# A change to a kernel

A Trainium2 kernel in raw Bass. Each change is traced through the code before it is run; then its result is given, and at the end why.

## The inputs

From the reference program:

~~~python
D_MODEL = 1024
BATCH = 1
SEQ = 256
DEPTH = 2
GRID_W = 64
CTX_LEN = 256
HEAD_DIM = 64
ATT_Q_HEADS = 8
ATT_KV_HEADS = 2
ATT_WINDOW = 128
ATT_BLOCK = 128
RET_HEADS = 4
RET_CHUNK = 128
RET_K_SCALE = HEAD_DIM ** -0.5
CONV_CH = 256
CONV_WIDTH = 31
ROPE_BASE = 10000.0
ROPE_FREQS = HEAD_DIM // 4
D_ATT = ATT_Q_HEADS * HEAD_DIM
D_RET = RET_HEADS * HEAD_DIM
D_MIX = D_ATT + D_RET + CONV_CH
ATT_KV_W = ATT_KV_HEADS * HEAD_DIM
C_ATT_K = 0
C_ATT_V = C_ATT_K + ATT_KV_W
C_RET_K = C_ATT_V + ATT_KV_W
C_RET_V = C_RET_K + D_RET
KV_COLS = C_RET_V + D_RET
C_ATT_Q = KV_COLS
C_RET_Q = C_ATT_Q + D_ATT
C_RET_G = C_RET_Q + D_RET
C_CONV = C_RET_G + D_RET
IN_COLS = C_CONV + 2 * CONV_CH
D_FF = 2816
N_EXPERTS = 8
TOP_K = 2
D_FF_EXPERT = 3584
N_DENSE = (DEPTH + 1) // 2
N_MOE = DEPTH // 2
EPS = 1e-6
NEG_INF = -1e30
kernel_name = 'hybrid_parallel_heads_dit_block'
~~~

The reference program's inputs, by name, type and shape:

~~~text
x: float32 [1, 256, 1024]
c: float32 [1, 1024]
ctx: float32 [1, 256, 1024]
c_ctx: float32 [1024]
ada_w: float32 [2, 1024, 6144]
ada_b: float32 [2, 6144]
norm1_w: float32 [2, 1024]
norm2_w: float32 [2, 1024]
w_in: float32 [2, 1024, 2304]
w_out: float32 [2, 1024, 1024]
q_norm_w: float32 [2, 64]
k_norm_w: float32 [2, 64]
attn_sink: float32 [2, 8]
ret_decay_f: float32 [2, 4]
ret_decay_b: float32 [2, 4]
ret_gn_w: float32 [2, 256]
conv_w: float32 [2, 31, 256]
conv_b: float32 [2, 256]
conv_ln_w: float32 [2, 256]
conv_ln_b: float32 [2, 256]
ffn_w_gate: float32 [1, 1024, 2816]
ffn_w_up: float32 [1, 1024, 2816]
ffn_w_down: float32 [1, 2816, 1024]
router_w: float32 [1, 1024, 8]
moe_w_gate: float32 [1, 8, 1024, 3584]
moe_w_up: float32 [1, 8, 1024, 3584]
moe_w_down: float32 [1, 8, 3584, 1024]
~~~

## The kernel

This version passes the check below. Parts that the changes do not touch are left out, as marked.

~~~python
from contextlib import ExitStack
import concourse.bass as bass
from concourse import mybir
ALU = mybir.AluOpType
ACT = mybir.ActivationFunctionType
AX = mybir.AxisListType
F32 = mybir.dt.float32
F32R = mybir.dt.float32r
I32 = mybir.dt.int32
P = 128
D_MODEL, SEQ, CTX_LEN, DEPTH = 1024, 256, 256, 2
HEAD_DIM, Q_HEADS, KV_HEADS, RET_HEADS = 64, 8, 2, 4
CONV_CH, CONV_WIDTH = 256, 31
D_FF, N_EXPERTS, D_FF_EXPERT = 2816, 8, 3584
GRID_W, ROPE_BASE, WINDOW = 64, 10000.0, 128
EPS = 1e-6
KT = D_MODEL // P
TT = SEQ // P
NT = 2 * TT
C_K, C_V, C_RK, C_RV, C_Q, C_RQ, C_RG, C_CONV, IN_COLS = 0, 128, 256, 512, 768, 1280, 1536, 1792, 2304
PCOLS = C_CONV
SLICE = 512
ITEM = KT * SLICE // 2
RAW = 4
PARTS = 4
FF_TILES = D_FF // P
EF_SLICES = D_FF_EXPERT // SLICE
PAIRS = N_EXPERTS // 2
PAIR_SLICES = 2 * EF_SLICES
PAIR_ITEMS = 6 * PAIR_SLICES
# ... lines 31 to 39 stand in the diff
N_SMALL = 12
def shape_constants():
    import numpy as np
# ... lines 43 to 55 left out
    c64 = np.stack([cos, cos], axis=2).reshape(TT, P, 64)
    s64 = np.stack([-sin, sin], axis=2).reshape(TT, P, 64)
    out["cos"] = c64.transpose(1, 0, 2).reshape(P, -1)
# ... lines 59 to 80 stand in the diff
        at += a.shape[1]
    return np.concatenate([a.astype(np.float32) for a in out.values()], axis=1), places
def build(nc, io, place):
    ctx = ExitStack()
    with ctx:
        def sb(name, shape, dt=F32):
            return ctx.enter_context(nc.sbuf_tensor(name, shape, dt))
        def sem(name):
            return ctx.enter_context(nc.semaphore(name))
        def phase(*tensors):
            guards = [nc.sbuf_tensor(name, [P, n], dt) for name, n, dt in tensors]
            handles = [g.__enter__() for g in guards]
            for g in reversed(guards):
                g.__exit__(None, None, None)
            return handles
        X = sb("X", [P, NT, D_MODEL])
        nconst = place["mask"][0]
        const = sb("const", [P, nconst])
# ... lines 99 to 105 stand in the diff
        convw = sb("convw", [P, 2, CONV_WIDTH])
# ... lines 107 to 136 left out
        most = sb("most", [P, 2])
# ... lines 138 to 158 stand in the diff
            ("gap_decay", (64 - 24 - 2) * KB - (4 * CBW + 8), F32), ("decay", 8 * KB, F32), ("SC", 8 * KB, F32), ("gb", 8 * KB, F32),
            ("PT", 4 * KB, F32), ("VW", 4 * KB, F32), ("hTr", 32 * KB, F32R), ("proj", 28 * KB, F32),
            ("QK", 10 * KB, F32), ("RO", 4 * KB, F32), ("ST", 2 * KB, F32), ("mask", 4 * KB, F32))
        _, heads_t, _, hTf_t, _, xn_t = phase(
            ("gap_heads", 96 * KB, F32), ("heads", 16 * KB, F32), ("gap_hTf", 16 * KB, F32), ("hTf", 16 * KB, F32),
            ("gap_xn", 12 * KB, F32), ("xn", 16 * KB, F32))
        _, SG_t, YG_t, _, HFr_t, HF_t = phase(
            ("gap_sg", 88 * KB, F32), ("SG", 4 * KB, F32), ("YG", 4 * KB, F32), ("gap_hfr", 32 * KB, F32),
            ("HFr", 44 * KB, F32R), ("HF", 4 * KB, F32))
        _, XEr_t, HTr_t, SA_t, ACC_t, PA_t, XF_t, HE_t, SCAT_t, _, SGE_t, GBX, YS = phase(
            ("gap_e", 96 * KB, F32), ("XEr", 16 * KB, F32R), ("HTr", 8 * KB, F32R), ("SA", 8 * KB, F32),
            ("ACC", 8 * KB, F32), ("PA", 9 * KB, F32), ("XF", 4 * KB, F32), ("HE", 4 * KB, F32),
            ("SCAT", 2 * KB, F32), ("gap_e2", 9 * KB, F32), ("SGE", 4 * KB, F32), ("GBX", 4 * KB, F32), ("YS", 4 * KB, F32))
        raw = raw_t[:, :].rearrange("p (s n) -> p s n", s=RAW)
# ... lines 173 to 180 stand in the diff
        dec = decay_t[:, :]
# ... lines 182 to 187 left out
        VW = VW_t[:, :].rearrange("p (t h d e) -> p t h d e", t=TT, h=RET_HEADS, d=2)
# ... lines 189 to 199 left out
        CV = AD_t[:, 0:1024].rearrange("p (t c) -> p t c", t=NT)
# ... lines 201 to 214 left out
        XF = XF_t[:, :].rearrange("p (k s) -> p k s", k=KT)
        WR = XF_t[:, :].rearrange("p (b i s) -> p b i s", b=2, i=4)
        HE = HE_t[:, :].rearrange("p (b n) -> p b n", b=2)
        SCAT = SCAT_t[:, :].rearrange("p (b n) -> p b n", b=2)
        SGE = SGE_t[:, :].rearrange("p (b n) -> p b n", b=2)
# ... lines 220 to 228 stand in the diff
        xe_high, xe_ready = sem("gathered_parts_high"), sem("gathered_parts_ready")
        ht_hi = sem("hidden_transposed_high")
        gate_half, up_half, down_half = sem("gate_half"), sem("up_half"), sem("down_half")
        v_full, v_done = sem("vector_bank_full"), sem("vector_bank_evacuated")
        a_full, a_done = sem("scalar_bank_full"), sem("scalar_bank_evacuated")
        tables_in, x_in, c_in = sem("tables_in"), sem("x_in"), sem("c_in")
# ... lines 235 to 241 stand in the diff
        dexp_in, dexp_out = sem("decay_exponents_ready"), sem("decay_exp_ready")
# ... lines 243 to 265 left out
        tap_done, pool_tap = sem("conv_tap_done"), sem("conv_tap_done_by_gpsimd")
# ... lines 267 to 271 left out
            def after(s, n=1):
                seen[s] = seen.get(s, 0) + n
                eng.wait_ge(s, seen[s])
# ... lines 275 to 277 left out
            def step(ins):
                n[0] += 1
                ins.then_inc(s, 1)
                eng.wait_ge(s, n[0])
# ... lines 282 to 284 left out
        def cols(w, a, b, k0=0, k1=KT):
            return w[k0 * P:k1 * P, a:b].rearrange("(k p) n -> p k n", p=P)
        IN_SLICES = [(C_Q, C_RQ), (0, 384), (384, 768), (C_RQ, C_CONV), (C_CONV, IN_COLS)]
        HALVES = ((0, KT // 2), (KT // 2, KT))
# ... lines 289 to 334 stand in the diff
            order += [("down", 0, g - 1), ("down", 1, g - 1)] if g else []
# ... lines 336 to 345 left out
        last_use = {}
        job = {}
        @block.tensor
        def _(pe):
# ... lines 350 to 372 left out
            def next_item():
                n = n_i[0]
                n_i[0] += 1
                _, k, width, _, s = items[n]
                pe.wait_ge(lo_ready, n + 1)
                hi, lo = (parts[:, s, i, 0:k * width].rearrange("p (k n) -> p k n", k=k) for i in range(2))
                return n, hi, lo
            def part_used(n, mm):
                n_u[0] += 1
                mm.then_inc(slot_used, 1)
                last_use[n] = (slot_used, n_u[0])
            def three(out, st, mv, start, stop):
                nc.tensor.matmul(out, st[0], mv[0], start=start, stop=False)
                nc.tensor.matmul(out, st[0], mv[1], start=False, stop=False)
# ... lines 387 to 417 stand in the diff
                    after(xn_ready, TT * len(streams))
# ... lines 419 to 532 left out
            def attention(layer):
# ... lines 534 to 549 left out
                def values(n):
# ... lines 551 to 555 left out
                    first = 0 if t < TT else TT
                    for kb in range(first, NT):
                        mm = nc.tensor.matmul(OB[:, head * 64:(head + 1) * 64], PT[:, n % 2, kb * P:(kb + 1) * P],
# ... lines 559 to 568 stand in the diff
                    if 2 <= n < len(its) + 2:
# ... lines 570 to 581 stand in the diff
                for t in tiles_of(layer):
# ... lines 583 to 623 left out
            def dense_ffn():
                for p0 in range(0, FF_TILES, HALF_FF):
                    for f in range(p0, p0 + HALF_FF):
                        n, hi, lo = next_item()
                        for half in range(2):
                            b = open_a(("gate", f)) if half == 0 else open_v(("up", f))
                            c0 = half * P
# ... lines 631 to 636 left out
                        last_use[n] = (v_full, n_v[0])
                    if p0 == 0:
                        spread_gate(5, (0, 1))
# ... lines 640 to 646 stand in the diff
                            n, hi, lo = next_item()
                            for f in range(f0, f1):
# ... lines 649 to 671 left out
                nc.tensor.matmul(b[:, 0:8], table("before"), chosen[:, 0, :], start=True, stop=True)
                nc.tensor.matmul(b[:, 8:16], table("ones"), chosen[:, 0, :], start=True, stop=False)
                nc.tensor.matmul(b[:, 8:16], table("before"), chosen[:, 1, :], start=False, stop=True)
# ... lines 675 to 685 left out
            def experts(part):
                G, U, Y, T, M = bank[0], bank[1], bank[2:4], bank[4:6], bank[6:8]
# ... lines 688 to 769 left out
            for layer in range(DEPTH):
# ... lines 771 to 782 stand in the diff
                project_in(layer)
# ... lines 784 to 786 left out
                retention(layer)
# ... lines 788 to 794 stand in the diff
# ... lines 795 to 806 left out
        def _(sp):
            sp.dma_start(cload[:, 0, :], io["c"].rearrange("b (p k) -> (b p) k", k=KT)).then_inc(c_in, 16)
            sp.dma_start(cload[:, 1, :], io["c_ctx"].rearrange("(p k) -> p k", k=KT)).then_inc(c_in, 16)
# ... lines 810 to 822 stand in the diff
                    sp.dma_start(dst[:, :, j * part_w:(j + 1) * part_w], src).then_inc(raw_loaded[s], 16)
            def expert_loads(part):
                before = BASE + part * PAIRS * PAIR_ITEMS
                sp.wait_ge(lo_ready, before)
                sp.wait_ge(v_full, job[("mixed", 1)])
# ... lines 828 to 852 left out
        def _(act):
# ... lines 854 to 861 left out
# ... lines 862 to 875 stand in the diff
                        act.wait_ge(v_full, job[("mixed", 0)])
# ... lines 877 to 884 stand in the diff
                act.dma_start(convwr[:, :], io["conv_w"][layer]).then_inc(small_in, 16)
                for dst, src in ((qkw[:, 0, :], "q_norm_w"), (qkw[:, 1, :], "k_norm_w"), (sink[:, :], "attn_sink"),
                                 (dlog[:, 0, :], "ret_decay_f"), (dlog[:, 1, :], "ret_decay_b"),
                                 (gnw[:, :], "ret_gn_w"), (lnw[:, :], "conv_ln_w"), (lnb[:, :], "conv_ln_b")):
                    src = io[src][layer]
                    act.dma_start(dst, src.unsqueeze(0).broadcast_to([P, src.shape[0]])).then_inc(small_in, 16)
# ... lines 891 to 899 stand in the diff
                        after(x_ready)
                    nc.scalar.activation(xn[:, t, :], X[:, t, :], ACT.Square, accum_out=ssq[:, t:t + 1]).then_inc(sq_ready, 1)
            def modulate(which):
                for kp in range(KT // 2):
                    b = take()
                    for kk in range(2):
                        k = 2 * kp + kk
                        ins = nc.scalar.activation(hTf[:, k, SEQ:2 * SEQ], b[:, kk * SEQ:(kk + 1) * SEQ], ACT.Identity,
                                                   bias=ada[:, 3 * which * KT + k, 1:2], scale=scl[:, which, k, 1:2])
                    ins.then_inc(a_done, 1)
                    for s, done in ((0, v_done), (1, a_done)):
                        act.wait_ge(done, job[("normalized", n_norm[0], kp, s)] + 1)
                        k, c = slice(2 * kp, 2 * kp + 2), slice(s * SEQ, (s + 1) * SEQ)
                        nc.scalar.activation(hTr[:, 0, k, c], hTf[:, k, c], ACT.Copy).then_inc(h_hi, 1)
                n_norm[0] += 1
            def copy_out(out, src):
                nc.scalar.activation(out, src, ACT.Copy).then_inc(a_done, 1)
            def gate_rows(rows, streams):
                for s in streams:
                    for half in range(2):
# ... lines 920 to 927 stand in the diff
                        head, turn = g * 4 + r, (n // 8) % 2
                        k0 = 0 if t < TT else SEQ
# ... lines 930 to 935 left out
                    if n >= 2:
                        m = n - 2
                        k0 = 0 if its[m][0] < TT else SEQ
                        b = take()
# ... lines 940 to 948 stand in the diff
                act.wait_ge(raw_loaded[r], i * (16 * PAIR_ITEMS // RAW)
                            + 16 * (loads_before[r] + part * PAIRS * PAIR_ITEMS // RAW + n // RAW + 1))
                act.wait_ge(*parts_free(i, n, part))
                nc.scalar.activation(parts[:, n % PARTS, 0, :], raw[:, r, :], ACT.Copy).then_inc(hi_ready, 1)
            def experts(part):
                G, T, M = bank[0], bank[4:6], bank[6]
                s0, j0 = part * N_EXPERTS * EF_SLICES, part * GATHERS
# ... lines 956 to 994 left out
            act.dma_start(routw[:, :, :], io["router_w"][0].rearrange("(k p) e -> p k e", p=P)).then_inc(router_in, 16)
            att_base = 0
            for layer in range(DEPTH):
                tiles = tiles_of(layer)
                nt = len(tiles)
# ... lines 1000 to 1020 stand in the diff
                nc.scalar.activation(dtok[:, :, :, :, :], dtok[:, :, :, :, :], ACT.Exp).then_inc(dexp_out, 1)
                for s, (a, b_) in enumerate(IN_SLICES[:-1]):
                    split_to(W + 2 * s + 3)
# ... lines 1024 to 1043 left out
                nc.scalar.activation(gates, CV[:, 0:nt, :], ACT.Silu).then_inc(act_mix, 1)
                for t in tiles:
                    for half in range(2):
                        n = job[("mix", layer, t, half)]
# ... lines 1048 to 1053 stand in the diff
                squares(tiles)
                if layer == 0:
# ... lines 1056 to 1058 left out
                    def hidden_high(f):
                        act.wait_ge(v_done, job[("up", f)] + 1)
                        nc.scalar.activation(HFr[:, 0, f % HALF_FF, :], HF[:, f % 2, :], ACT.Copy).then_inc(ff_hi, 1)
# ... lines 1062 to 1089 left out
        def _(pool):
# ... lines 1091 to 1099 left out
            step(nc.gpsimd.memset(nhalf[:, :], -0.5))
# ... lines 1101 to 1107 stand in the diff
                    lo = 0 if t in tiles_of(layer) else 8
                    after(qss_ready)
                    rsqrt(qrs[:, t, lo:], qst[:, t, lo:], qss[:, t, lo:], 1.0 / HEAD_DIM).then_inc(qrs_ready, 1)
                after(dexp_out, 2)
                pool.wait_ge(v_done, job[("in", layer, 384, 2)] + 1)
# ... lines 1113 to 1144 left out
        def _(dve):
# ... lines 1146 to 1150 left out
            def split_to(stop):
                while n_lo[0] < stop:
                    n = n_lo[0]
                    n_lo[0] += 1
                    _, k, width, r, s = items[n]
                    dve.wait_ge(hi_ready, n + 1)
                    nc.vector.tensor_tensor(parts[:, s, 1, 0:k * width], raw[:, r, 0:k * width], parts_f[:, s, 0, 0:k * width],
                                            ALU.subtract).then_inc(lo_ready, 1)
# ... lines 1159 to 1163 left out
            def emptied():
                dve.wait_ge(v_done, n_v[0])
            def tt(out, a, b, op):
                return nc.vector.tensor_tensor(out, a, b, op)
            def copy_out(out, src):
# ... lines 1169 to 1196 stand in the diff
                    nc.vector.tensor_scalar(xn[:, t, :], X[:, t, :], rstd[:, t:t + 1], None, ALU.mult).then_inc(xn_ready, 1)
            def modulate(which, streams):
                def low(kp):
                    for s in streams:
                        after(h_hi)
                        k, c = slice(2 * kp, 2 * kp + 2), slice(s * SEQ, (s + 1) * SEQ)
                        tt(hTr[:, 1, k, c], hTf[:, k, c], hTr_f[:, 0, k, c], ALU.subtract).then_inc(h_lo, 1)
                for kp in range(KT // 2):
                    b = take()
                    for kk in range(2):
                        k = 2 * kp + kk
                        ins = nc.vector.tensor_scalar(hTf[:, k, 0:SEQ], b[:, kk * SEQ:(kk + 1) * SEQ], scl[:, which, k, 0:1],
                                                      ada[:, 3 * which * KT + k, 0:1], ALU.mult, ALU.add)
                    ins.then_inc(v_done, 1)
                    if streams and kp:
                        low(kp - 1)
                if streams:
# ... lines 1214 to 1219 stand in the diff
                step(ins)
                for h in range(RET_HEADS):
                    nc.vector.scalar_tensor_tensor(decay[:, h, :], behind, dneg[:, h, 1:2], decay[:, h, :], ALU.mult, ALU.add)
                for h in range(RET_HEADS):
                    ins = tt(dtok[:, :, :, h, :].rearrange("p w t d -> p (w t) d"), expo,
                             dneg[:, h, :].unsqueeze(1).broadcast_to([P, 4, 2]), ALU.mult)
                ins.then_inc(dexp_in, 1)
# ... lines 1227 to 1345 left out
            def attention(layer, base):
                its = [(t, r, g) for t in tiles_of(layer) for r in range(4) for g in range(2)]
# ... lines 1348 to 1350 left out
                def tap(k):
                    src, acc = CB[:, 0, 0:ns, k:k + SEQ], CA[:, 0, 0:ns, :]
                    if k == 0:
                        ins = nc.vector.tensor_scalar(acc, src, convw[:, 0, 0:1], vcols[:, 2 * KT:2 * KT + 1], ALU.mult, ALU.add)
                    else:
# ... lines 1356 to 1363 stand in the diff
                        head, turn = g * 4 + r, (n // 8) % 2
                        k0 = 0 if t < TT else SEQ
# ... lines 1366 to 1368 left out
                        nc.vector.tensor_tensor_reduce(SC[:, n % 4, k0:], b[:, k0:], mask[:, t % TT, k0:], 1.0, 3 * BIG_NEG,
                                                       ALU.add, ALU.max, mx[:, turn, head:head + 1]).then_inc(v_done, 1)
# ... lines 1371 to 1373 left out
                        if n % 8 == 7:
                            dve.wait_ge(negm_ready, layer_negm + n + 1)
                            tt(esink[:, turn, :], negm[:, turn, :], sink[:, :], ALU.add).then_inc(sarg_ready, 1)
                        for c in range(n * per, min((n + 1) * per, CONV_WIDTH)):
# ... lines 1378 to 1386 stand in the diff
                        turn = tile % 2
# ... lines 1388 to 1391 left out
                        tt(proj[:, tile, C_Q:C_RQ].rearrange("p (h d) -> p h d", d=HEAD_DIM), OB[:, :].rearrange("p (h d) -> p h d", d=HEAD_DIM),
# ... lines 1393 to 1402 stand in the diff
                for t in range(nt):
                    ins = nc.vector.bn_stats(bst[:, t, :], CV[:, t, :])
                step(ins)
# ... lines 1406 to 1411 stand in the diff
                step(ins)
                c = CV[:, 0:nt, :]
                step(tt(c, c, lnw[:, :].unsqueeze(1).broadcast_to([P, nt, 256]), ALU.mult))
                tt(c, c, lnb[:, :].unsqueeze(1).broadcast_to([P, nt, 256]), ALU.add).then_inc(ln_ready, 1)
# ... lines 1416 to 1482 left out
            def experts(part):
                U, Y, T, M = bank[1], bank[2:4], bank[4:6], bank[6:8]
# ... lines 1485 to 1549 left out
                    pair(i, False)
# ... lines 1551 to 1575 stand in the diff
                retention(layer, att_base + NT)
# ... lines 1577 to 1599 left out
                if layer == 0:
# ... lines 1601 to 1604 left out
                    for p0 in range(0, FF_TILES, HALF_FF):
                        for f in range(p0, p0 + HALF_FF):
# ... lines 1607 to 1610 left out
                            tt(HF[:, f % 2, :], b[:, :], SG[:, f % 2, :], ALU.mult).then_inc(v_done, 1)
# ... lines 1612 to 1614 left out
                            split_to(n)
# ... lines 1616 to 1622 stand in the diff
                                    for t in tiles:
                                        add_gated(half, t, p0 > 0 and half == 1)
# ... lines 1625 to 1652 left out
    arrays, io = {}, {}
    tables, place = shape_constants()
# ... lines 1655 to 1657 left out
        io[name] = nc.dram_tensor(f"in_{name}_dram", a.shape, _mybir.dt.from_np(a.dtype), kind="ExternalInput").ap()
# ... lines 1659 to 1662 left out
~~~

## The check

Each version is built for the chip and then run in the instruction-level simulator with its race detector on. The run must end, and the outputs must be finite and agree with the reference within bounds. A version can fail by a data race, a semaphore race, a deadlock, NaN or inf, wrong values, a read of memory that it has not written, or a refusal by the build. The simulator fills memory that was never written with NaN and refuses most reads of bytes that still belong to an earlier tile.

## Change 1, to the kernel above

~~~diff
--- before.py
+++ after.py
@@ -31,9 +31,9 @@
 GATHERS = N_EXPERTS + 1
 HALF_FF = FF_TILES // 2
 ADA_SLICES = 6 * D_MODEL // SLICE
-ADA_ROWS = 4 * ADA_SLICES
-ADA_ITEMS = 2 * ADA_SLICES
-COND_PAD = ADA_ROWS - 4
+EARLY = 4
+ADA_COLS = 2 * ADA_SLICES
+COND_PAD = 30
 RO_TAP = (12, 12)
 CREDIT = 2
 BIG_NEG = -1.0e30
@@ -59,22 +59,26 @@
     out["sin"] = s64.transpose(1, 0, 2).reshape(P, -1)
     j = (np.arange(TT) * P)[None, :, None] + part[:, None, None]
     i = np.arange(SEQ)[None, None, :]
-    out["ahead"] = np.maximum(i - j, 0).reshape(P, -1)
-    out["behind"] = np.maximum(j - i, 0).reshape(P, -1)
+    distance = [np.maximum(i - j, 0).reshape(P, -1), np.maximum(j - i, 0).reshape(P, -1)]
     tok = (np.arange(TT) * P)[None, :] + part[:, None]
     e = np.stack([np.stack([SEQ - 1 - tok, tok], -1), np.stack([tok + 1, SEQ - tok], -1)], 1)
     out["exponents"] = e.reshape(P, -1)
     out["before"] = (part[:, None] < part[None, :]) * 1.0
     out["ones"] = np.ones((P, P))
     fold = np.zeros((P, ADA_SLICES, 2))
+    same, mixed = np.zeros((P, ADA_SLICES, 2)), np.zeros((P, ADA_SLICES, 2))
     for s in range(ADA_SLICES):
-        for r in range(4):
-            fold[4 * s + r, s, r % 2] = 1.0
-        fold[4 * ADA_SLICES + s, s, :] = 1.0
+        for r in range(2):
+            fold[2 * s + r::32, s, r] = 1.0
+        same[s if s < EARLY else ADA_SLICES + s, s, :] = 1.0
+        mixed[ADA_SLICES + s if s < EARLY else s, s, :] = 1.0
     out["fold"] = fold.reshape(P, -1)
+    out["bias_same"] = same.reshape(P, -1)
+    out["bias_mixed"] = mixed.reshape(P, -1)
     out["slots"] = np.tile(np.arange(P), (P, 1))
     out["experts"] = np.tile(np.arange(N_EXPERTS), (P, 1))
     out["mask"] = out.pop("mask")
+    out["ahead"], out["behind"] = distance
     at, places = 0, {}
     for name, a in out.items():
         places[name] = (at, a.shape[1])
@@ -99,7 +103,8 @@
         ada = sb("ada", [P, 48, 2])
         scl = sb("scl", [P, 2, KT, 2])
         cload = sb("cload", [P, 2, KT])
-        condf = sb("condf", [P, KT, 2])
+        cond = sb("cond", [P, KT, 2 * COND_PAD + 2])
+        biasr = sb("biasr", [2 * ADA_SLICES, SLICE])
         vrows = sb("vrows", [2 * KT + 2, P])
         vcols = sb("vcols", [P, 2 * KT + 2])
         convwr = sb("convwr", [CONV_WIDTH, CONV_CH])
@@ -138,21 +143,20 @@
         mosti = sb("mosti", [P, 1], I32)
         bank = [ctx.enter_context(nc.psum_tensor(f"bank{i}", [P, 512], F32)) for i in range(8)]
         VB, AB, OB = bank[0:4], bank[4:7], bank[7]
-        rows_bank = (OB, VB[3])
+        rows_bank = (OB, VB[3], VB[3])
         def table(name):
             a, n = place[name]
             return const[:, a:a + n]
         ident = table("identity")
         cos64 = table("cos").rearrange("p (t k) -> p t k", t=TT)
         sin64 = table("sin").rearrange("p (t a h f) -> p t a h f", t=TT, a=2, h=2)
-        ahead, behind = table("ahead"), table("behind")
         expo = table("exponents").rearrange("p (w d) -> p w d", d=2)
         KB = 256
         raw_t, parts_t = phase(("raw", 32 * KB, F32), ("parts", 64 * KB, F32R))
-        cond_t, row_t = [None] * DEPTH, [None] * DEPTH
-        for layer, cond_kb, row_kb in ((0, 80, 83), (1, 64, 27)):
-            _, cond_t[layer] = phase((f"gap_cond{layer}", cond_kb * KB, F32), (f"cond{layer}", KT * (2 * COND_PAD + 4), F32R))
-            _, row_t[layer] = phase((f"gap_row{layer}", row_kb * KB, F32), (f"row{layer}", SLICE, F32))
+        row_t = [None] * 3
+        for group, row_kb in ((0, 92), (1, 27), (2, 27)):
+            _, row_t[group] = phase((f"gap_row{group}", row_kb * KB, F32), (f"row{group}", SLICE, F32))
+        _, distance_t = phase(("gap_distance", 80 * KB, F32), ("distance", 4 * KB, F32))
         CBW = SEQ + CONV_WIDTH - 1
         (_, AD_t, CB_t, AKT, _, decay_t, SC_t, gb, PT_t, VW_t, hTr_t, proj_t, QK_t, RO_t, ST_t, mask_t) = phase(
             ("gap_ad", 16 * KB, F32), ("AD", 8 * KB, F32), ("CB", 4 * CBW + 4 + 4, F32), ("AKT", 2 * KB, F32),
@@ -173,8 +177,7 @@
         parts = parts_t[:, :].rearrange("p (s two n) -> p s two n", s=PARTS, two=2)
         parts_f = parts_t[:, :].bitcast(F32).rearrange("p (s two n) -> p s two n", s=PARTS, two=2)
         row = [t[:, :] for t in row_t]
-        cond = [t[:, :].rearrange("p (k c) -> p k c", k=KT) for t in cond_t]
-        cond_f32 = [t[:, :].bitcast(F32).rearrange("p (k c) -> p k c", k=KT) for t in cond_t]
+        ahead, behind = distance_t[:, 0:2 * SEQ], distance_t[:, 2 * SEQ:4 * SEQ]
         AD = AD_t[:, :].rearrange("p (h k) -> p h k", h=RET_HEADS)
         CB = CB_t[:, 0:4 * CBW].rearrange("p (c s n) -> p c s n", c=2, s=2)
         AKT = AKT[:, :]
@@ -220,9 +223,10 @@
         raw_loaded = [sem(f"raw_loaded{i}") for i in range(RAW)]
         hi_ready, lo_ready = sem("weights_high_ready"), sem("weights_low_ready")
         slot_used = sem("parts_used")
-        cond_hi, cond_f = sem("cond_high_ready"), sem("cond_silu_ready")
         cond_clear = sem("cond_cleared")
-        rows_full, rows_out, cols_full = sem("modulation_rows_full"), sem("modulation_rows_ready"), sem("modulation_columns_full")
+        ada_used = sem("modulation_weights_used")
+        distance_in = sem("distances_in")
+        rows_out, cols_full, vectors_full = sem("modulation_rows_ready"), sem("modulation_columns_full"), sem("vectors_full")
         h_hi, h_lo = sem("h_high_ready"), sem("h_low_ready")
         mix_hi = sem("mix_high_ready")
         ff_hi, ff_lo = sem("ffn_high_ready"), sem("ffn_low_ready")
@@ -235,7 +239,7 @@
         mask_in = sem("mask_in")
         small_in, bias_in, router_in = sem("small_in"), sem("bias_in"), sem("router_in")
         cond_ready = sem("cond_ready")
-        mod_ready = sem("modulation_ready")
+        mod1_ready, mod2_ready = sem("first_modulation_ready"), sem("second_modulation_ready")
         sq_ready, rstd_ready, xn_ready = sem("squares_ready"), sem("rstd_ready"), sem("normalized_ready")
         x_ready = sem("residual_ready")
         dneg_ready, dln_ready = sem("decay_arg_ready"), sem("decay_ln_ready")
@@ -289,46 +293,63 @@
         items = []
         first = {}
         ff_split = [(0, 4), (4, 8), (8, HALF_FF)]
-        def ada_item(layer, h, r, s):
-            w = io["ada_w"][layer][:, (h // 2) * SLICE:(h // 2 + 1) * SLICE].rearrange("(p k) n -> p k n", k=KT)
-            k0, k1 = HALVES[h % 2]
-            items.append(([w[:, k0:k1, :]], k1 - k0, SLICE, r, s))
+        order_in = []
+        adas = []
+        ADA_FIRST = [0, 2 * EARLY, 2 * EARLY + 2 * ADA_SLICES, 4 * ADA_SLICES]
+        def split_item(srcs, k, width, r, s):
+            order_in.append((False, len(items)))
+            items.append((srcs, k, width, r, s))
+        def ada_item(layer, s, half, r):
+            w = io["ada_w"][layer][:, s * SLICE:(s + 1) * SLICE].rearrange("(p k) n -> p k n", k=KT)
+            k0, k1 = HALVES[half]
+            order_in.append((True, len(adas)))
+            adas.append((w[:, k0:k1, :], s, half, r))
+        def ada_items(group):
+            slices = ([(0, s) for s in range(EARLY)],
+                      [(0, s) for s in range(EARLY, ADA_SLICES)] + [(1, s) for s in range(EARLY)],
+                      [(1, s) for s in range(EARLY, ADA_SLICES)])[group]
+            n = 0
+            for layer, s in slices:
+                for half in range(2):
+                    ada_item(layer, s, half, n % (2 if group else RAW))
+                    n += 1
         for layer in range(DEPTH):
             if layer == 0:
-                for h in range(ADA_ITEMS):
-                    ada_item(0, h, h % RAW, h % 3)
+                ada_items(0)
             first["in", layer] = len(items)
             n = 0
             for a, b in IN_SLICES:
                 for k0, k1 in HALVES:
-                    items.append(([cols(io["w_in"][layer], a, b, k0, k1)], k1 - k0, b - a, n % 2, (n + layer) % 2))
+                    split_item([cols(io["w_in"][layer], a, b, k0, k1)], k1 - k0, b - a, n % 2, (n + layer) % 2)
                     n += 1
-            if layer == 0:
-                first["ada", 1] = len(items)
-                for h in range(ADA_ITEMS):
-                    ada_item(1, h, h % 2, h % 2)
+            ada_items(layer + 1)
             first["out", layer] = len(items)
             for h in range(2):
                 for k0, k1 in HALVES:
-                    items.append(([cols(io["w_out"][layer], h * SLICE, (h + 1) * SLICE, k0, k1)],
-                                  k1 - k0, SLICE, n % 2, (n + layer) % 2))
+                    split_item([cols(io["w_out"][layer], h * SLICE, (h + 1) * SLICE, k0, k1)],
+                               k1 - k0, SLICE, n % 2, (n + layer) % 2)
                     n += 1
             if layer == 0:
                 first["ffn"] = len(items)
                 n = 0
                 for p0 in range(0, FF_TILES, HALF_FF):
                     for f in range(p0, p0 + HALF_FF):
-                        items.append(([cols(io["ffn_w_gate"][0], f * P, (f + 1) * P), cols(io["ffn_w_up"][0], f * P, (f + 1) * P)],
-                                      KT, 2 * P, n % 3, n % 3))
+                        split_item([cols(io["ffn_w_gate"][0], f * P, (f + 1) * P), cols(io["ffn_w_up"][0], f * P, (f + 1) * P)],
+                                   KT, 2 * P, n % 3, n % 3)
                         n += 1
                     for h in range(2):
                         for f0, f1 in ff_split:
-                            items.append(([io["ffn_w_down"][0][(p0 + f0) * P:(p0 + f1) * P, h * SLICE:(h + 1) * SLICE]
-                                           .rearrange("(k p) n -> p k n", p=P)], f1 - f0, SLICE, n % 3, n % 3))
+                            split_item([io["ffn_w_down"][0][(p0 + f0) * P:(p0 + f1) * P, h * SLICE:(h + 1) * SLICE]
+                                        .rearrange("(k p) n -> p k n", p=P)], f1 - f0, SLICE, n % 3, n % 3)
                             n += 1
                 assert n % 3 == 1
         BASE = len(items)
-        loads_before = [sum(len(it[0]) for it in items if it[3] == s) for s in range(RAW)]
+        loads_before = [0] * RAW
+        split_loaded, ada_loaded = {}, {}
+        for is_ada, n in order_in:
+            r, more = (adas[n][3], 1) if is_ada else (items[n][3], len(items[n][0]))
+            loads_before[r] += more
+            (ada_loaded if is_ada else split_loaded)[n] = loads_before[r]
         order = []
         for g in range(PAIR_SLICES):
             order += [("gate", 0, g), ("gate", 1, g), ("up", 0, g), ("up", 1, g)]
@@ -387,31 +408,33 @@
                 return nc.tensor.matmul(out, st[1], mv[0], start=False, stop=stop)
             n_h = [0]
             def ada_product():
-                layer, h = divmod(n_h[0], ADA_ITEMS)
+                n = n_h[0]
                 n_h[0] += 1
-                s, (k0, k1) = h // 2, HALVES[h % 2]
-                n, hi, lo = next_item()
-                b = rows_bank[layer]
-                for k in range(k0, k1):
-                    st = cond[layer][:, k, COND_PAD - 4 * s:COND_PAD - 4 * s + ADA_ROWS]
-                    nc.tensor.matmul(b[0:ADA_ROWS, :], st, hi[:, k - k0, :], start=(h == 0 and k == 0), stop=False)
-                    mm = nc.tensor.matmul(b[0:ADA_ROWS, :], st, lo[:, k - k0, :], start=False,
-                                          stop=(h == ADA_ITEMS - 1 and k == KT - 1))
-                if h < ADA_ITEMS - 1:
-                    part_used(n, mm)
-                else:
-                    mm.then_inc(rows_full, 1)
-                    last_use[n] = (rows_full, layer + 1)
-            def ada_columns(layer):
-                after(bias_in, 16)
+                group = 0 if n < ADA_FIRST[1] else 1 if n < ADA_FIRST[2] else 2
+                opening, closing = n == ADA_FIRST[group], n + 1 == ADA_FIRST[group + 1]
+                _, s, half, r = adas[n]
+                pe.wait_ge(raw_loaded[r], 16 * ada_loaded[n])
+                w = raw[:, r, :].rearrange("p (k n) -> p k n", k=KT // 2)
+                b = rows_bank[group]
+                c0 = COND_PAD - 2 * s
+                for j in range(KT // 2):
+                    mm = nc.tensor.matmul(b[32 * j:32 * j + 32, :], cond[:, half * KT // 2 + j, c0:c0 + 32], w[:, j, :],
+                                          start=opening, stop=closing)
+                mm.then_inc(ada_used, 1)
+            def fold_rows(group):
+                after(rows_out)
+                c0, c1 = ((0, 2 * EARLY), (0, ADA_COLS), (2 * EARLY, ADA_COLS))[group]
+                fold = table("fold")[:, c0:c1]
+                bias = table("bias_mixed" if group == 1 else "bias_same")[0:2 * ADA_SLICES, c0:c1]
+                for j in range(SLICE // P):
+                    out = OB[:, ADA_COLS * j + c0:ADA_COLS * j + c1]
+                    nc.tensor.matmul(out, row[group][:, j * P:(j + 1) * P], fold, start=True, stop=False)
+                    mm = nc.tensor.matmul(out, biasr[:, j * P:(j + 1) * P], bias, start=False, stop=True)
+                mm.then_inc(cols_full, 1)
+            def turn_vectors():
                 after(small_in, 16 * N_SMALL)
-                if layer == 0:
-                    after(rows_out)
-                for j in range(SLICE // P):
-                    nc.tensor.matmul(OB[:, 24 * j:24 * j + 24], row[layer][0:ADA_ROWS + ADA_SLICES, j * P:(j + 1) * P],
-                                     table("fold")[0:ADA_ROWS + ADA_SLICES, :], start=True, stop=True)
                 nc.tensor.transpose(OB[:, 96:96 + 2 * KT + 2], vrows[:, :], ident[0:2 * KT + 2, 0:2 * KT + 2])\
-                    .then_inc(cols_full, 1)
+                    .then_inc(vectors_full, 1)
             def turn_normalized(streams, first_chunk=0, last_chunk=KT, credits=False):
                 signals = [down_half, down_done] * CREDIT if credits else []
                 if first_chunk == 0:
@@ -559,10 +582,10 @@
                                               proj[:, kb, C_V + 64 * g:C_V + 64 * g + 64],
                                               start=(kb == first), stop=(kb == NT - 1))
                     mm.then_inc(att_done, 1)
-                if layer == 0:
-                    ring_v[0], turn_v[0] = 3, turn_v[0] % 3
-                    after(cond_ready)
-                    pe.wait_ge(v_done, user_v[3] + 1)
+                ring_v[0], turn_v[0] = 3, turn_v[0] % 3
+                pe.wait_ge(v_done, user_v[3] + 1)
+                ada_from = 2 if layer == 0 else 0
+                ada_to = ada_from + ADA_FIRST[layer + 2] - ADA_FIRST[layer + 1]
                 for n in range(len(its) + 3):
                     if n < len(its):
                         scores(n)
@@ -570,12 +593,11 @@
                         turn(n - 2)
                     if n >= 3:
                         values(n - 3)
-                    if layer == 0 and 2 <= n < ADA_ITEMS + 2:
+                    if ada_from <= n < ada_to:
                         ada_product()
                 after(att_read)
-                if layer == 0:
-                    after(rows_out)
-                    ring_v[0] = len(VB)
+                fold_rows(layer + 1)
+                ring_v[0] = len(VB)
             def turn_conv(layer):
                 pe.wait_ge(tap_done, CONV_WIDTH * (layer + 1))
                 pe.wait_ge(pool_tap, CONV_WIDTH * (layer + 1))
@@ -640,7 +662,7 @@
                         pe.wait_ge(a_done, n_a[0])
                     after(ff_lo, HALF_FF)
                     if p0:
-                        ada_columns(1)
+                        turn_vectors()
                     for half in range(2):
                         outs = [open_v() for _ in range(NT)]
                         for f0, f1 in ff_split:
@@ -771,12 +793,14 @@
                 streams = (0, 1) if layer == 0 else (0,)
                 if layer == 0:
                     after(cond_ready)
-                    for _ in range(ADA_ITEMS - 4):
+                    for _ in range(2 * EARLY - 2):
                         ada_product()
                     turn_normalized((0, 1), 0, KT - 1)
-                    for _ in range(4):
+                    for _ in range(2):
                         ada_product()
-                    ada_columns(0)
+                    after(bias_in, 16)
+                    turn_vectors()
+                    fold_rows(0)
                     turn_normalized((0, 1), KT - 1, KT)
                 else:
                     turn_normalized((0, 1))
@@ -788,7 +812,7 @@
                 attention(layer)
                 turn_conv(layer)
                 turn_mix(layer)
-                after(mod_ready)
+                after(mod2_ready)
                 spread_gate(2, streams)
                 project_out(layer)
                 turn_normalized(streams, credits=layer == 1)
@@ -810,13 +834,21 @@
             sp.dma_start(const[:, :], io["shape_tables"][:, 0:nconst]).then_inc(tables_in, 16)
             sp.dma_start(X[:, 0:TT, :], io["x"].rearrange("b (t p) n -> p (b t) n", p=P)).then_inc(x_in, 16)
             sp.dma_start(X[:, TT:NT, :], io["ctx"].rearrange("b (t p) n -> p (b t) n", p=P)).then_inc(x_in, 16)
+            a, n = place["ahead"]
+            sp.dma_start(distance_t[:, :], io["shape_tables"][:, a:a + 2 * n]).then_inc(distance_in, 16)
             holder = [None] * RAW
-            for n, (srcs, k, width, s, _) in enumerate(items):
+            for is_ada, n in order_in:
+                s = adas[n][3] if is_ada else items[n][3]
                 if holder[s] is not None:
-                    sp.wait_ge(lo_ready, holder[s] + 1)
+                    was_ada, before = holder[s]
+                    sp.wait_ge(ada_used if was_ada else lo_ready, before + 1)
+                holder[s] = (is_ada, n)
+                if is_ada:
+                    sp.dma_start(raw[:, s, :].rearrange("p (k n) -> p k n", k=KT // 2), adas[n][0]).then_inc(raw_loaded[s], 16)
+                    continue
+                srcs, k, width, _, _ = items[n]
                 if n == first["ffn"] + 2:
                     sp.wait_ge(v_full, job[("mixed", 0)])
-                holder[s] = n
                 dst = raw[:, s, 0:k * width].rearrange("p (k n) -> p k n", k=k)
                 part_w = width // len(srcs)
                 for j, src in enumerate(srcs):
@@ -862,14 +894,12 @@
             n_hi = [0]
             n_norm = [0]
             holders = [None] * PARTS
-            loads = [0] * RAW
             def split_to(stop):
                 while n_hi[0] < stop:
                     n = n_hi[0]
                     n_hi[0] += 1
-                    srcs, k, width, r, s = items[n]
-                    loads[r] += len(srcs)
-                    act.wait_ge(raw_loaded[r], 16 * loads[r])
+                    _, k, width, r, s = items[n]
+                    act.wait_ge(raw_loaded[r], 16 * split_loaded[n])
                     if holders[s] is not None:
                         act.wait_ge(*last_use[holders[s]])
                     if n == first["ffn"] + 2:
@@ -877,8 +907,8 @@
                     holders[s] = n
                     nc.scalar.activation(parts[:, s, 0, 0:k * width], raw[:, r, 0:k * width], ACT.Copy).then_inc(hi_ready, 1)
             def small_loads(layer):
-                b = io["ada_b"][layer]
-                act.dma_start(row[layer][ADA_ROWS:ADA_ROWS + ADA_SLICES, :], b.rearrange("(s n) -> s n", n=SLICE)).then_inc(bias_in, 16)
+                if layer == 0:
+                    act.dma_start(biasr[:, :], io["ada_b"].rearrange("l (s n) -> (l s) n", n=SLICE)).then_inc(bias_in, 16)
                 for r, name in ((0, "norm1_w"), (KT, "norm2_w"), (2 * KT, "conv_b")):
                     v = io[name][layer].rearrange("(k p) -> k p", p=P)
                     act.dma_start(vrows[r:r + v.shape[0], :], v).then_inc(small_in, 16)
@@ -891,9 +921,6 @@
             def mask_load():
                 a, n = place["mask"]
                 act.dma_start(mask_t[:, :], io["shape_tables"][:, a:a + n]).then_inc(mask_in, 16)
-            def cond_high(layer):
-                after(cond_clear)
-                nc.scalar.activation(cond[layer][:, :, COND_PAD:COND_PAD + 2], condf[:, :, :], ACT.Copy).then_inc(cond_hi, 1)
             def squares(tiles, x_in_tiles=True):
                 for t in tiles:
                     if x_in_tiles:
@@ -920,8 +947,6 @@
                         copy_out(rows[:, s, half * 512:(half + 1) * 512], take()[:, :])
             def attention(layer, base):
                 its = [(t, r, g) for t in tiles_of(layer) for r in range(4) for g in range(2)]
-                if layer == 0:
-                    cond_high(1)
                 for n in range(len(its) + 2):
                     if n < len(its):
                         t, r, g = its[n]
@@ -940,9 +965,7 @@
                         if m >= 2:
                             act.wait_ge(att_done, base + m - 1)
                         copy_out(PT[:, m % 2, k0:], b[:, k0:])
-                    if layer == 0 and n < ADA_ITEMS:
-                        split_to(first["ada", 1] + n + 1)
-                    if n == len(its) - 4:
+                    if n == (len(its) - 4 if layer == 0 else len(its) + 1):
                         split_to(first["out", layer] + 2)
             def split_expert(i, n, part):
                 r = n % RAW
@@ -1000,21 +1023,22 @@
                 if layer == 0:
                     small_loads(0)
                     act.wait_ge(c_in, 32)
-                    nc.scalar.activation(condf[:, :, :], cload[:, :, :].rearrange("p s k -> p k s"), ACT.Silu).then_inc(cond_f, 1)
-                    act.wait_ge(cond_f, 1)
-                    cond_high(0)
-                    split_to(3)
+                    after(cond_clear)
+                    nc.scalar.activation(cond[:, :, COND_PAD:COND_PAD + 2], cload[:, :, :].rearrange("p s k -> p k s"), ACT.Silu)\
+                        .then_inc(cond_ready, 1)
                     mask_load()
                     act.wait_ge(x_in, 32)
                 squares(range(NT), x_in_tiles=layer > 0)
                 if layer:
                     mask_load()
+                    a, n = place["ahead"]
+                    act.dma_start(distance_t[:, :], io["shape_tables"][:, a:a + 2 * n]).then_inc(distance_in, 16)
                 after(dneg_ready)
                 step(nc.scalar.activation(dln[:, :, :], dneg[:, :, :], ACT.Exp))
                 nc.scalar.activation(dln[:, :, :], dln[:, :, :], ACT.Ln, bias=1.0).then_inc(dln_ready, 1)
                 W = first["in", layer]
                 split_to(W + 2)
-                after(mod_ready)
+                after(mod1_ready)
                 modulate(0)
                 after(dexp_in)
                 nc.scalar.activation(decay, decay, ACT.Exp).then_inc(dexp_out, 1)
@@ -1048,6 +1072,7 @@
                         act.wait_ge(v_full, n + 1)
                         nc.scalar.activation(hTr[:, 0, 4 * half:4 * half + 4, t * P:(t + 1) * P],
                                              v_bank[n][:, :].rearrange("p (k n) -> p k n", k=4), ACT.Copy).then_inc(mix_hi, 1)
+                after(mod2_ready)
                 gate_rows(GB, (0, 1) if layer == 0 else (0,))
                 O = first["out", layer]
                 split_to(O + 4 if layer else O + 7)
@@ -1101,7 +1126,7 @@
             for layer in range(DEPTH):
                 nt = len(tiles_of(layer))
                 root_squares(NT)
-                pool.wait_ge(mod_ready, layer + 1)
+                pool.wait_ge(mod1_ready, layer + 1)
                 pool.wait_ge(lo_ready, first["in", layer])
                 nc.gpsimd.memset(CB, 0.0).then_inc(pad_ready, 1)
                 for t in range(NT):
@@ -1169,28 +1194,23 @@
                 nc.vector.tensor_copy(out, src).then_inc(v_done, 1)
             def per_group(v, width):
                 return v.unsqueeze(2).broadcast_to([P, v.shape[1], width])
-            def cond_low(layer):
-                c = COND_PAD
-                zeros = ident[:, 0:2 * c + 4].unsqueeze(1).broadcast_to([P, KT, 2 * c + 4])
-                nc.vector.tensor_scalar(cond[layer][:, :, :], zeros, 0.0, None, ALU.mult).then_inc(cond_clear, 1)
-                after(cond_hi)
-                tt(cond[layer][:, :, c + 2:c + 4], condf[:, :, :], cond_f32[layer][:, :, c:c + 2], ALU.subtract).then_inc(cond_ready, 1)
-            def ada_rows(layer):
-                after(rows_full)
-                nc.vector.tensor_copy(row[layer][0:ADA_ROWS, :], rows_bank[layer][0:ADA_ROWS, :]).then_inc(rows_out, 1)
-            def ada_columns(layer):
-                if layer == 0:
-                    ada_rows(0)
+            def ada_rows(group):
+                dve.wait_ge(ada_used, ADA_FIRST[group + 1])
+                nc.vector.tensor_copy(row[group], rows_bank[group][:, :]).then_inc(rows_out, 1)
+            def ada_columns(group):
+                s0, s1 = ((0, EARLY), (0, ADA_SLICES), (EARLY, ADA_SLICES))[group]
                 after(cols_full)
-                nc.vector.tensor_copy(vcols[:, :], OB[:, 96:96 + 2 * KT + 2])
-                step(nc.vector.tensor_copy(ada[:, :, :].rearrange("p (s j) r -> p j s r", s=ADA_SLICES),
-                                           OB[:, 0:96].rearrange("p (j s r) -> p j s r", s=ADA_SLICES, r=2)))
-                for which in range(2):
-                    c = (1 + 3 * which) * KT
-                    ins = nc.vector.scalar_tensor_tensor(scl[:, which, :, :], ada[:, c:c + KT, :], 1.0,
-                                                         vcols[:, which * KT:(which + 1) * KT].unsqueeze(2).broadcast_to([P, KT, 2]), ALU.add, ALU.mult)
-                ins.then_inc(mod_ready, 1)
-                dve.wait_ge(mod_ready, layer + 1)
+                step(nc.vector.tensor_copy(ada[:, :, :].rearrange("p (s j) r -> p j s r", s=ADA_SLICES)[:, :, s0:s1, :],
+                                           OB[:, 0:96].rearrange("p (j s r) -> p j s r", s=ADA_SLICES, r=2)[:, :, s0:s1, :]))
+            def vectors():
+                after(vectors_full)
+                step(nc.vector.tensor_copy(vcols[:, :], OB[:, 96:96 + 2 * KT + 2]))
+            def scale_columns(which, ready, n):
+                c = (1 + 3 * which) * KT
+                nc.vector.scalar_tensor_tensor(scl[:, which, :, :], ada[:, c:c + KT, :], 1.0,
+                                               vcols[:, which * KT:(which + 1) * KT].unsqueeze(2).broadcast_to([P, KT, 2]),
+                                               ALU.add, ALU.mult).then_inc(ready, 1)
+                dve.wait_ge(ready, n)
             def scale_tokens(tiles):
                 for t in tiles:
                     after(rstd_ready)
@@ -1214,6 +1234,7 @@
                     low(KT // 2 - 1)
             def decay_arguments():
                 after(dln_ready)
+                after(distance_in, 16)
                 step(tt(dneg[:, :, :], dmin[:, :, :], dln[:, :, :], ALU.subtract))
                 for h in range(RET_HEADS):
                     ins = nc.vector.tensor_scalar(decay[:, h, :], ahead, dneg[:, h, 0:1], None, ALU.mult)
@@ -1356,8 +1377,6 @@
                         dve.wait_ge(tap_done, layer * CONV_WIDTH + k)
                         ins = nc.vector.scalar_tensor_tensor(acc, src, convw[:, 0, k:k + 1], acc, ALU.mult, ALU.add)
                     ins.then_inc(tap_done, 1)
-                if layer == 0:
-                    cond_low(1)
                 for n in range(len(its) + 3):
                     if n < len(its):
                         t, r, g = its[n]
@@ -1378,9 +1397,7 @@
                             tap(c)
                     if n >= 2:
                         next(rest, None)
-                    if layer == 0 and 0 < n <= ADA_ITEMS:
-                        split_to(first["ada", 1] + n)
-                    if n == len(its) - 4:
+                    if n == (len(its) - 4 if layer == 0 else len(its) + 2):
                         split_to(first["out", layer] + 2)
                     if n >= 10 and (n - 10) % 8 == 0:
                         tile = (n - 10) // 8
@@ -1393,10 +1410,9 @@
                            per_group(rsum[:, turn, :], HEAD_DIM), ALU.mult).then_inc(att_read, 1)
             def conv_norm(layer):
                 nt = len(tiles_of(layer))
-                if layer == 0:
-                    dve.wait_ge(tap_done, CONV_WIDTH)
-                    dve.wait_ge(pool_tap, CONV_WIDTH)
-                    ada_rows(1)
+                dve.wait_ge(tap_done, (layer + 1) * CONV_WIDTH)
+                dve.wait_ge(pool_tap, (layer + 1) * CONV_WIDTH)
+                ada_rows(layer + 1)
                 for t in range(nt):
                     copy_out(CV[:, t, :], take()[:, 0:256])
                 emptied()
@@ -1406,6 +1422,8 @@
                 for t in range(nt):
                     ins = nc.vector.bn_aggr(bag[:, t, :], bst[:, t, :])
                 ins.then_inc(cv_var, 1)
+                ada_columns(layer + 1)
+                scale_columns(1, mod2_ready, layer + 1)
                 after(cv_rstd)
                 for t in range(nt):
                     ins = nc.vector.tensor_scalar(CV[:, t, :], CV[:, t, :], bag[:, t, 0:1], lnr[:, t:t + 1], ALU.subtract, ALU.mult)
@@ -1551,25 +1569,25 @@
                 expert_out(PAIRS, -1)
                 add_scattered(PAIRS, -1)
             dve.wait_ge(tables_in, 16)
-            cond_low(0)
+            nc.vector.memset(cond[:, :, :], 0.0).then_inc(cond_clear, 1)
             att_base = 0
             for layer in range(DEPTH):
                 tiles = tiles_of(layer)
                 layer_negm = 0 if layer == 0 else 8 * NT
                 if layer == 0:
-                    split_to(3)
                     after(small_in, 16 * N_SMALL)
                 nc.vector.tensor_scalar(nsink[:, :], sink[:, :], -1.0, None, ALU.mult)
                 logit = dlog[:, :, :].rearrange("p d h -> p h d")
                 nc.vector.tensor_scalar(dmin[:, :, :], logit, 0.0, None, ALU.min)
                 nc.vector.scalar_tensor_tensor(dneg[:, :, :], logit, -1.0, logit, ALU.mult, ALU.min)\
                     .then_inc(dneg_ready, 1)
+                scale_tokens(range(NT))
                 if layer == 0:
-                    split_to(ADA_ITEMS - 6)
-                scale_tokens(range(NT))
+                    ada_rows(0)
+                    vectors()
+                    ada_columns(0)
+                    scale_columns(0, mod1_ready, 1)
                 split_to(first["in", layer] + 2)
-                if layer == 0:
-                    ada_columns(0)
                 modulate(0, (0, 1))
                 decay_arguments()
                 projections(layer)
@@ -1616,7 +1634,8 @@
                         hidden_low(p0 + HALF_FF - 1)
                         if p0:
                             after(small_in, 16 * N_SMALL)
-                            ada_columns(1)
+                            vectors()
+                            scale_columns(0, mod1_ready, 2)
                         for half in range(2):
                             for j in range(len(ff_split)):
                                 if j == len(ff_split) - 1:
~~~

### Trace

1. Hunks in order.
- Constants: `EARLY`, `ADA_COLS` = 24, `COND_PAD` = 30 replace the row counts.
- Tables: `ahead`/`behind` go behind `mask`; `fold` is rewritten; `bias_same` and `bias_mixed` are new.
- SBUF: `cond` [128, 8, 62] and `biasr` [24, 512] replace `condf`.
- Banks and phases: `rows_bank = (OB, VB[3], VB[3])`, three `row_t`, `distance_t`; the `cond` phases go.
- Semaphores: `ada_used`, `distance_in`, `vectors_full`, `mod1_ready`, `mod2_ready`; `rows_full`, `cond_hi`, `cond_f`, `mod_ready` go.
- Items: modulation weights leave `items`, enter `adas`, and share `order_in`.
- TensorE: `ada_product` reads `raw` directly; `fold_rows` and `turn_vectors` replace `ada_columns`.
- Attention and FFN on TensorE: interleave range, `fold_rows(layer+1)`, `turn_vectors()`.
- TensorE layer start: six products, a normalized turn, two products, `turn_vectors()`, `fold_rows(0)`.
- SP: loads follow `order_in`.
- ScalarE: `cond` by Silu, new load counts, distance load in layer 1, `mod2_ready` wait.
- GpSimd: waits on `mod1_ready`.
- VectorE: `ada_rows(group)`, `ada_columns(group)`, `vectors`, `scale_columns`, `conv_norm`, start of layer 0.

2. Does the stationary window stay inside `cond`? `c0 = COND_PAD - 2 * s`: s=0 gives 30..61, s=4 gives 22..53, s=11 gives 8..39. The width is 62. The two filled columns 30 and 31 land at rows 2s and 2s+1 of each quadrant. The table line `fold[2 * s + r::32, s, r] = 1.0` sums rows 2s+r, +32, +64, +96, which are the four k partial sums. The arithmetic agrees.

3. Who writes `cond` first? VectorE: `nc.vector.memset(cond[:, :, :], 0.0).then_inc(cond_clear, 1)`. ScalarE then waits `after(cond_clear)` and writes columns 30:32, incrementing `cond_ready`; TensorE waits `after(cond_ready)`. The chain covers all 62 columns.

4. Are the products legal and their flags sound? Both operands are F32 with K=128; outputs start at partitions 0, 32, 64, 96, the column tile positions. `start=opening` is true for all four j of the first item, each in its own quadrant, and the Trainium skill's PSUM page gives the zero region as bank times quadrants written, so the four starts do not clear one another. For group 0, n runs 0..7: opening at 0, closing at 7.

5. Loads in group 0: slots 0,1,2,3,0,1,2,3. Items 4..7 wait `ada_used` 1..4 before reloading, and TensorE waits `raw_loaded[r]` at 16 for items 0..3 and 32 for items 4..7. The following `in` items on slots 0 and 1 wait `ada_used` 5 and 6. ScalarE's `split_loaded[n]` counts both kinds cumulatively, so its first wait on slot 0 is 48. No count slips.

6. Group 1 and group 2 counts: `ADA_FIRST` = [0, 8, 32, 48]. Layer 0 has 32 attention trips and runs products at n = 2..25; layer 1 has 16 trips and runs them at n = 0..15. `split_to(first["out", layer] + 2)` comes at n=28 in layer 0, and in layer 1 at n=17 on ScalarE and n=18 on VectorE. Those lie after the products that free the raw slots, so no wait cycle shows there.

7. Group 0's rows live in `OB`, bank 7. The reader is VectorE: `dve.wait_ge(ada_used, ADA_FIRST[group + 1])`, that is 8, then `nc.vector.tensor_copy(row[group], rows_bank[group][:, :]).then_inc(rows_out, 1)`. It reads all 128 partitions and all 512 columns of `OB`.
What does TensorE do after its eighth product? `after(bias_in, 16)`, then `turn_vectors()`, which runs `after(small_in, 16 * N_SMALL)` and then `nc.tensor.transpose(OB[:, 96:96 + 2 * KT + 2], ...)`. This writes `OB[:, 96:114]` on 128 partitions. Only the next call, `fold_rows(0)`, opens with `after(rows_out)`.
Could another wait order the transpose after the copy? `bias_in` and `small_in` are incremented by DMAs issued from ScalarE, which do not depend on that copy. The intervening `turn_normalized((0, 1), 0, KT - 1)` precedes the last two products, whereas the copy needs `ada_used` 8, the increment of the last product. So no wait between that product and the transpose can stand for the copy. The removed code had `if layer == 0: after(rows_out)` ahead of every `OB` write, transpose included.

8. How do the two run? `ada_used` reaches 8 when the last product completes; VectorE then starts its 512-column PSUM read, while TensorE's next instruction is the transpose into columns 96..113 of the same bank. Nothing orders them. The bytes overlap, so the copy may take vector data for modulation rows in those 18 columns. Even without byte overlap, the Trainium skill's PSUM page says a TensorE write and a VectorE read of one bank and quadrant at once raise a collision. The suspicion stands.

9. A second place: `vectors()` reads `OB[:, 96:114]` after `vectors_full`, and `fold_rows(0)` writes `OB[:, 0:8]`, `OB[:, 24:32]` and so on once `rows_out` arrives. `rows_out` comes from the copy that precedes `vectors()`, so this read and those writes are unordered too, in one bank. Columns are disjoint, but the bank is shared.

10. Remaining places. Groups 1 and 2 gather in `VB[3]` behind `user_v[3] + 1`, with `ring_v[0] = 3` until `fold_rows(layer + 1)` has waited for `rows_out`; `OB` there is guarded by `after(att_read)`. In the FFN, `turn_vectors()` writes `OB` after `after(mod2_ready)` earlier on TensorE, so group 1's `OB` reader is done. `row_t[1]` at 27 KB overlaps `CB`, whose taps are awaited by `tap_done` and `pool_tap` before `ada_rows`. `distance_t` is awaited with `after(distance_in, 16)`.

11. Space: `cond` +1984, `condf` −64, `biasr` +2048, tables −4096 +192: about 64 bytes more per partition; the total cannot be formed.

12. Ranking: the missing order between the `OB` copy and the vector transpose is met first, early in layer 0 and on every schedule, since no semaphore links them. The `vectors()` read beside `fold_rows(0)` comes just after. Wrong values could follow, but the race detector should report the unordered PSUM accesses first.

Verdict before the run: it fails with a data race (chance of passing: 4 in 100).

### Result

The version failed with a data race.

~~~text
PsumBankConflict: PSUM bank conflict (core 0): DVE READ(bank7) and the earlier PE WRITE(bank7) both use PSUM bank 7, partitions 0-31, and nothing orders them: the earlier instruction is PE instruction #61 and engine DVE is only synchronized with PE instructions through #60.
Prior Instruction I-125 :  PE Matmult wait:S[small_in]>=192 out=[dt.float32@bank7_set+96:[[512, 128], [1, 18]]] in=[dt.float32@const_set:[[856, 18], [1, 18]], dt.float32@vrows_set:[[128, 18], [1, 128]]] start_tensor_calc=True stop_tensor_calc=True is_transpose=True tile_size=(32, 128) tile_position=(0, 0)  update:S[vectors_full]++1
Current Instruction I-14476 : DVE TensorCopy wait:S[modulation_weights_used]>=8 out=[dt.float32@row0_set:[[512, 128], [1, 512]]] in=[dt.float32@bank7_set:[[512, 128], [1, 512]]]  update:S[modulation_rows_ready]++1
~~~

## Trying a fix

Steps 7 and 8 found it: PE #61 is the transpose into `bank7+96`, and I-14476 the `ada_rows(0)` copy. Calling `fold_rows(0)` first puts its `rows_out` wait ahead of both writers; `vectors()` then reads after all of them, closing step 9 too.

~~~diff
--- before.py
+++ after.py
@@ -800,6 +800,6 @@
                         ada_product()
                     after(bias_in, 16)
+                    fold_rows(0)
                     turn_vectors()
-                    fold_rows(0)
                     turn_normalized((0, 1), KT - 1, KT)
                 else:
~~~

All writes to `OB` follow `rows_out`. VectorE's `vectors_full` wait comes after the transpose, hence after the earlier fold matmuls; its `cols_full` wait is then already met, so no read meets a write and no wait cycle forms. Counts and space are unchanged. The risk left is a second fault, hidden until now, in the later groups, the overlays of `distance` and the rows, or the left-out lines. Chance of passing: 80 in 100.

The patched version passed the check.

The run confirms that the patched version passes the whole check; it was not run on a chip. The patch cures the fault and gives up only the two racing overlaps: the transpose beside the row copy, and the folds beside the `vectors()` read. The forecast's "All writes to `OB` follow `rows_out`" is too wide: group 0's products write `OB` before the row copy. True of the folds and the transpose. No other place to mend shows.

## Why change 1 failed

By the Trainium skill's page "PSUM — Partial Sum Buffer", a TensorE write and a VectorE read of one bank and quadrant need an order. Before the change, `ada_columns` waited `after(rows_out)` for layer 0 ahead of both folds and transpose. A chip could be harmed too: that page gives a hardware error and mostly wrong data for such an overlap, and the transpose can overwrite rows not yet copied.

The trace in hindsight. The verdict before the run was right, and steps 7 and 8 decided it: they named the pair that the message names. One sentence of step 7 is too wide: the removed wait did not stand ahead of every `OB` write, since layer 0's products wrote `OB` before it; it stood ahead of the folds and the transpose.

Step 9's second pair, the `vectors()` read beside the `fold_rows(0)` writes, is not confirmed by the message. By the code it was real: the folds waited only for the row copy, which comes before `vectors()` on VectorE. The patched version does not have it, since `vectors_full` is now raised after the folds. The pass settles, for the checker, the placements and counts of steps 4 to 6 and 10, and shows that the space total left open in step 11 fits.

To carry over. When a helper that waited once before several writes to a PSUM bank is split in two, check that the writes of the part now called first are still ordered after the other engine's read of the bank, by that part's own wait or by an earlier one.
